# A change to a kernel

A Trainium2 kernel in Tile for eight cores. Each change is traced through the code before it is run; then its result is given, and at the end why.

## The inputs

From the reference program:

~~~python
D_MODEL = 1024
BATCH = 1
SEQ = 1024
DEPTH = 2
N_MIXERS = 2
N_POOL_LAYERS = (DEPTH + 1) // 2
N_MLSTM_LAYERS = DEPTH // 2
POOL_WINDOWS = (2, 4, 8, 16)
N_POOL_GROUPS = len(POOL_WINDOWS)
POOL_GROUP_DIM = D_MODEL // N_POOL_GROUPS
N_HEADS = 4
DV = D_MODEL // N_HEADS
DQK = DV // 2
CHUNK = 64
QK_W = N_HEADS * DQK
V_W = N_HEADS * DV
MLSTM_IN_W = 2 * QK_W + 2 * V_W + 2 * N_HEADS
D_FF = int(math.ceil(8 * D_MODEL / 3 / 256) * 256)
EPS = 1e-6
kernel_name = "hybrid_pool_mlstm_swiglu_trunk"
_drawn_inputs = setup_float32
def setup_float32(seed: int = 0) -> dict:
    key = jax.random.key(0)
    ks = jax.random.split(key, 16)
    f32 = jnp.float32
    nrm = lambda k, shape, s: jax.random.normal(k, shape, f32) * s
    fgate_bias = jnp.linspace(3.0, 6.0, N_HEADS, dtype=f32)
    gate_bias = jnp.concatenate([
        nrm(ks[6], (N_MLSTM_LAYERS, N_HEADS), 0.1),
        fgate_bias[None, :] + nrm(ks[7], (N_MLSTM_LAYERS, N_HEADS), 0.1)], axis=-1)
    return {
        "x": nrm(ks[0], (BATCH, SEQ, D_MODEL), 1.0),
        "pool_norm": 1.0 + nrm(ks[1], (N_POOL_LAYERS, D_MODEL), 0.02),
        "pool_w": nrm(ks[2], (N_POOL_LAYERS, N_POOL_GROUPS, POOL_GROUP_DIM, POOL_GROUP_DIM), POOL_GROUP_DIM ** -0.5),
        "pool_scale": 0.5 + nrm(ks[3], (N_POOL_LAYERS, D_MODEL), 0.05),
        "mlstm_norm": 1.0 + nrm(ks[4], (N_MLSTM_LAYERS, D_MODEL), 0.02),
        "mlstm_w_in": nrm(ks[5], (N_MLSTM_LAYERS, D_MODEL, MLSTM_IN_W), D_MODEL ** -0.5),
        "mlstm_gate_bias": gate_bias,
        "mlstm_head_norm": 1.0 + nrm(ks[8], (N_MLSTM_LAYERS, V_W), 0.02),
        "mlstm_w_out": nrm(ks[9], (N_MLSTM_LAYERS, V_W, D_MODEL), V_W ** -0.5),
        "ffn_norm": 1.0 + nrm(ks[10], (DEPTH, D_MODEL), 0.02),
        "ffn_w_in": nrm(ks[11], (DEPTH, D_MODEL, 2 * D_FF), D_MODEL ** -0.5),
        "ffn_w_out": nrm(ks[12], (DEPTH, D_FF, D_MODEL), D_FF ** -0.5),
        "final_norm": 1.0 + nrm(ks[13], (D_MODEL,), 0.02),
    }
def setup_float32(seed=0):
    import zlib
    import numpy as np
    out = dict(_drawn_inputs(seed))
    spreads = {}
    factors = {'pool_norm': 4.416, 'mlstm_norm': 3.206, 'mlstm_head_norm': 6.903, 'final_norm': 2.741}
    for name, (base, spread) in spreads.items():
        noise = np.random.default_rng([zlib.crc32(name.encode()), seed]).standard_normal(out[name].shape)
        drawn = base * np.exp(spread * noise) if base else spread * noise
        out[name] = __import__('jax').numpy.asarray(drawn.astype(out[name].dtype))
    for name, factor in factors.items():
        out[name] = (out[name] * factor).astype(out[name].dtype)
    return out
def setup_inputs():
    return {k: jnp.asarray(v).astype(jnp.bfloat16) for k, v in setup_float32(0).items()}
~~~

## The kernel

This version passes the check below. Parts that the changes do not touch are left out, as marked.

~~~python
import numpy as np
import ml_dtypes
import concourse.bass as bass
from concourse import mybir
from concourse.libnrt import (
    PhysicalAddress,
    get_dma_mask_from_physical,
    logical_to_physical_core_id,
)
F32 = mybir.dt.float32
BF16 = mybir.dt.bfloat16
ACTF = mybir.ActivationFunctionType
ALU = mybir.AluOpType
AX = mybir.AxisListType
POOL = mybir.EngineType.Pool
D = 1024
KB = 8
T = 256
DFF = 2816
FH = DFF // 2
NF = FH // 128
WINS = (2, 4, 8, 16)
EPS = 1e-6
BIG = 1e30
LNEXP = "natural_log_exp_and_others"
CHUNKS = ((0, 2), (2, 3), (5, 3), (8, 3))
GROUPS = [list(range(8))]
def input_shard_spec():
    return {
        "mlstm_w_out": (None, "hbm", None),
        "mlstm_head_norm": (None, "hbm"),
    }
# ... lines 33 to 51 left out
def _coef_tables():
    tab = np.zeros((4, 16), np.float32)
    for p in range(4):
        for k in range(3):
            j = p ^ (k + 1)
            for k2 in range(3):
                l = p ^ (k2 + 1)
                tab[p, k * 3 + k2] = 1.0 if (j < p and j <= l < p) else 0.0
            tab[p, 9 + k] = 1.0 if j < p else 0.0
            tab[p, 12 + k] = 0.0 if j < p else -BIG
    return tab
def _bounce(phys, dst):
    pa = PhysicalAddress.from_phys(dst)
    return pa, get_dma_mask_from_physical(phys, dst)
def kernel(tc, ins, outs):
# ... lines 67 to 85 left out
    with ExitStack() as es:
        es.enter_context(tc.manual_schedule(engines={mybir.EngineType.PE, mybir.EngineType.Activation, mybir.EngineType.DVE}))
        const = es.enter_context(tc.tile_pool(name="const", bufs=1))
        wpool = es.enter_context(tc.tile_pool(name="wts", bufs=1))
        act_p = es.enter_context(tc.tile_pool(name="acts", bufs=1))
        work = es.enter_context(tc.tile_pool(name="work", bufs=3))
        ps = es.enter_context(tc.tile_pool(name="psum", bufs=1, space=bass.MemoryType.PSUM))
        def bank(dt=F32):
            return ps.tile([128, 512 if dt == F32 else 1024], dt, name="bank", tag="bank", bufs=8)
        SYNC = mybir.DependencyInfo(mybir.DependencyClass.Sync, mybir.DependencyReason.DATA)
        x = ins["x"]
        identb = const.tile([128, 128], BF16, name="identb")
        xh = act_p.tile([128, D], BF16, name="xh", tag="vt")
        xb = act_p.tile([128, 2, D], BF16, name="xb", tag="og")
        band = act_p.tile([128, 4, 144], BF16, name="band", tag="gT")
        band1 = act_p.tile([128, 4, 128], BF16, name="band1", tag="kw")
        bandh = const.tile([128, 4, 16], BF16, name="bandh")
        vrow = const.tile([8, 128], BF16, name="vrow")
        vrowf = const.tile([16, 128], BF16, name="vrowf")
        pw = wpool.tile([128, 4, 2, 256], BF16, name="pw", tag="pw")
        vrow2 = const.tile([12, 128], BF16, name="vrow2")
        vsrc = ((vrow, 0, "pool_norm", 8), (vrowf, 0, "ffn_norm", 16), (vrow2, 0, "mlstm_norm", 8), (vrow2, 8, "mlstm_head_norm", 4))
        def vload(eng, i):
            t_, r0, nm, n = vsrc[i]
            eng.dma_start(t_[r0 : r0 + n, :], ins[nm][:, :].rearrange("l (r c) -> (l r) c", c=128))
        pws = ins["pool_w"][0].rearrange("g (cb p) d -> p g cb d", p=128)
        pws_ = act_p.tile([128, 4, 2, 256], BF16, name="pws", tag="fin")
        sbc = act_p.tile([128, D], BF16, name="sbc", tag="fsb")
        srow = const.tile([1, D], BF16, name="srow")
        ones1 = const.tile([128, 128], BF16, name="ones1")
        nc.vector.memset(ones1[:], 1.0)
        wrm = const.tile([128, 512], BF16, name="wrm")
# ... lines 118 to 134 left out
        def wload(dst, src):
            depth = depth_now[0]
            inst = nc.sync.dma_start(dst, src)
            if len(loads) >= depth:
                tc.add_manual_dep(inst.ins, loads[-depth].ins.name, SYNC, reason="few loads in flight")
            loads.append(inst)
# ... lines 141 to 145 left out
        def load_later(n, after):
            for i in range(n):
                wload(*later.pop(0))
                if i == 0:
                    tc.add_manual_dep(loads[-1].ins, after.ins.name, SYNC, reason="exchange first")
        def load_ffn(l, small_loads=None):
            for c, (b0, nb) in enumerate(CHUNKS):
                n = nb * 128
                tg = wpool.tile([128, KB, n], BF16, name=f"wg{l}{c}", tag=f"wg{c}")
                tu = wpool.tile([128, KB, n], BF16, name=f"wu{l}{c}", tag=f"wu{c}")
# ... lines 156 to 166 left out
            for c, (b0, nb) in enumerate(CHUNKS):
                t_ = wo[l][c] = wpool.tile([128, nb, D], BF16, name=f"wo{l}{c}", tag=f"wo{c}")
# ... lines 169 to 173 left out
        def queue_out1():
            for w in range(2):
                off = par * FH if w == 0 else FH - par * FH
                for c, (b0, nb) in enumerate(CHUNKS):
                    src = w_out[1, bass.ds(off + b0 * 128, nb * 128), bass.ds(par * 512, 512)].rearrange("(fb p) d -> p fb d", p=128)
                    later.append((wo[1][c][:, :, w * 512 : (w + 1) * 512], src))
        wm = ins["mlstm_w_in"]
        wgt = wpool.tile([128, KB, 4], BF16, name="wgt")
        tabs = const.tile([128, 3, 128], F32, name="tabs")
        tri, maskbig, identf = tabs[:, 0, :], tabs[:, 1, :], tabs[:, 2, :]
        gb = const.tile([128, 4], BF16, name="gb")
        coef = const.tile([128, 16], F32, name="coef")
        gfin = const.tile([128, 512], BF16, name="gfin")
        def cols(off, n):
            return wm[0, :, bass.ds(off, n)].rearrange("(kb p) n -> p kb n", p=128)
        def small_loads():
            vload(nc.sync, 2)
            vload(nc.sync, 3)
            nc.sync.dma_start(tabs[:], tab_d[:, :].rearrange("p (a t) -> p a t", a=3))
            nc.sync.dma_start(gb[:, 0:2], ins["mlstm_gate_bias"][0, bass.ds(par * 2, 2)].partition_broadcast(128))
            nc.sync.dma_start(gb[:, 2:4], ins["mlstm_gate_bias"][0, bass.ds(par * 2 + 4, 2)].partition_broadcast(128))
            nc.sync.dma_start(coef[:], coef_d[bass.ds(pr, 1), :].flatten().partition_broadcast(128))
        load_ffn(0, small_loads)
        depth_now[0] = 3
        wkq = wpool.tile([128, KB, 512], BF16, name="wkq", tag="wkq")
        wk, wq = wkq[:, :, 0:256], wkq[:, :, 256:512]
        wvo = wpool.tile([128, KB, 1024], BF16, name="wvo", tag="wvo")
        wv, wog = wvo[:, :, 0:512], wvo[:, :, 512:1024]
        wmo = wpool.tile([128, 4, D], BF16, name="wmo")
# ... lines 203 to 218 left out
        ssq = const.tile([128, 4], F32, name="ssq")
        nc.vector.memset(ssq[:], 1.0)
        epsb = const.tile([128, 1], F32, name="epsb")
        nc.vector.memset(epsb[:], EPS)
        lneps = const.tile([128, 1], F32, name="lneps")
        nc.vector.memset(lneps[:], float(np.log(EPS)))
        ones_d = const.tile([128, 128], BF16, name="ones_d")
        nc.vector.memset(ones_d[:], 1.0 / D)
        ones_h = const.tile([128, 128], BF16, name="ones_h")
        nc.vector.memset(ones_h[:], 1.0 / 256)
        onesf = const.tile([128, 128], F32, name="onesf")
        nc.vector.memset(onesf[:], 1.0)
        zer = const.tile([128, 128], F32, name="zer")
        nc.vector.memset(zer[:], 0.0)
        def keep_warm(n):
            wps = bank()
            for _ in range(n):
                nc.tensor.matmul(wps[:], lhsT=ones1[:], rhs=wrm[:], start=True, stop=True)
        keep_warm(10)
        junk = [act_p.tile([128, 512], BF16, name=f"junk{i}", tag=("yo", "yo1")[i]) for i in range(2)]
        ssv = const.tile([128, 4], F32, name="ssv")
        nc.vector.memset(ssv[:], 1.0)
        rs = const.tile([128, 4], F32, name="rs")
        def ssq_split(src, np_, c):
            nc.scalar.activation(junk[0][0:np_, :], src[:, 0:512], ACTF.Square, accum_out=ssq[0:np_, c : c + 1])
            nc.vector.scalar_tensor_tensor(
                junk[1][0:np_, :], src[:, 512:D], 1.0, src[:, 512:D], op0=ALU.mult, op1=ALU.mult, accum_out=ssv[0:np_, c : c + 1]
            )
        def rstd_small(dst, src):
            nc.scalar.activation(dst, src, ACTF.Ln, scale=1.0 / D, bias=epsb[:])
            nc.scalar.activation(dst, dst, ACTF.Exp, scale=-0.5)
        def transposes(b):
            xp = bank(BF16)
            for j in range(KB):
                nc.tensor.transpose(xp[:, j * 128 : (j + 1) * 128], xb[:, b, j * 128 : (j + 1) * 128], identb[:])
            return xp
# ... lines 255 to 270 left out
        vec = const.tile([128, 24], F32, name="vec")
        vec2 = const.tile([128, 12], F32, name="vec2")
# ... lines 273 to 280 left out
        bs0 = act_p.tile([128, 4, 144], BF16, name="bs0", tag="qI")
        bs1 = const.tile([128, 4, 128], BF16, name="bs1")
        bsh = const.tile([128, 4, 16], BF16, name="bsh")
# ... lines 284 to 287 left out
        g_pool, g_ml, g_f = vec[:, 0:8], vec2[:, 0:8], (vec[:, 8:16], vec[:, 16:24])
        hn = vec2[:, 8:12]
        HS = (slice(0, 128), slice(128, 256))
        ALLT = slice(0, T)
        hT = act_p.tile([128, KB, T], F32, name="hT", tag="hT")
        pooled = act_p.tile([128, KB, T], BF16, name="pooled", tag="sb")
# ... lines 294 to 308 left out
        def square(src, n):
            sq = work.tile([128, 512], BF16, name="sq", tag="sq", bufs=4)
            sq = sq[:, 0 : n * 128].rearrange("p (j t) -> p j t", j=n)
            nc.scalar.activation(sq, src, ACTF.Square)
            return sq
        def norm_mm(sqp, sqs, n0, n1):
            n = n1 - n0
            for jj in range(n):
                nc.tensor.matmul(sqp, lhsT=ones_d[:], rhs=sqs[:, jj, :], start=n0 + jj == 0, stop=n0 + jj == KB - 1)
        def rstd(sqp, n):
            rb = work.tile([128, n], F32, name="rb", tag=f"rb{n}", bufs=2)
            nc.scalar.activation(rb[:], sqp, ACTF.Ln, bias=epsb[:])
            nc.scalar.activation(rb[:], rb[:], ACTF.Exp, scale=-0.5)
            return rb
        def scale_h(xn, gv, rb, hs):
            for j in range(KB):
                nc.vector.scalar_tensor_tensor(
                    xn[:, j, hs], hT[:, j, hs], gv[:, j : j + 1], rb[:], op0=ALU.mult, op1=ALU.mult
                )
        sqs = []
        def pool_mix(g):
# ... lines 330 to 338 left out
            sq = work.tile([128, 512], BF16, name="sq", tag="sq", bufs=4)
# ... lines 340 to 342 left out
            sqs.append(sqv)
        def norm_half(r, hf, xn, gv, between=None):
            sqp = bank()
            for p, (a, b) in enumerate(PCS):
                norm_mm(sqp[:, 0:128], r[p], a, b)
            if between:
                between()
            rb = rstd(sqp[:, 0:128], 128)
            scale_h(xn, gv, rb, HS[hf])
        xn0 = act_p.tile([128, KB, T], BF16, name="xn0", tag="xn")
        a0 = act_p.tile([128, NF, T], BF16, name="a0", tag="ffa")
# ... lines 354 to 369 left out
        def ffn0_act(gu, f):
            sg = work.tile([128, T], F32, name="sg", tag="sg", bufs=2)
            nc.scalar.activation(sg[:], gu[:, 0:T], ACTF.Silu)
            nc.vector.tensor_tensor(a0[:, f, :], gu[:, T : 2 * T], sg[:], op=ALU.mult)
# ... lines 374 to 390 left out
        for hf in range(2):
            scale_h(xn0, g_f[0], rstd(sqp0[hf][:, 0:128], 128), HS[hf])
        gus = {}
        sb = act_p.tile([128, 2, 1024], BF16, name="sb", tag="sb")
        rv0 = act_p.tile([128, 2, 1024], BF16, name="rv0", tag="rv0")
        rv1 = act_p.tile([128, 2, 1024], BF16, name="rv1", tag="rv1")
        rcv = act_p.tile([128, 3, 2, 260], BF16, name="rcv")
        scv = act_p.tile([128, 3, 4], F32, name="scv")
        def pair_send(cc, pieces):
            for arm in tc.SwitchCoreId([POOL], n=128):
                dst = arm.pa.phys ^ 1
                assert dst == logical_to_physical_core_id(arm.logical ^ 1, 0, trn_type="TRN2")
                pa, mask = _bounce(arm.pa.phys, dst)
                inc = bin(mask).count("1")
                for rv_, sd, sem in pieces:
                    sd = sd(arm.logical % 2) if callable(sd) else sd
                    rv_ = rv_(arm.logical % 2) if callable(rv_) else rv_
                    cc.remote_dma(rv_, sd, remote_sem=sem, pid=pa.pnc, routing_id=pa.rid, dma_engine_mask=mask)
            return inc
        def quad_send(cc, pieces):
            for arm in tc.SwitchCoreId([POOL], n=128):
                dsts = [logical_to_physical_core_id(arm.logical ^ (2 * (k + 1)), 0, trn_type="TRN2") for k in range(3)]
                order = sorted(range(3), key=lambda k: bin(get_dma_mask_from_physical(arm.pa.phys, dsts[k])).count("1"))
                masks, taken = {}, 0
                for k in order:
                    m = get_dma_mask_from_physical(arm.pa.phys, dsts[k])
                    free = [e for e in range(16) if (m & ~taken) >> e & 1][:4]
# ... lines 418 to 420 left out
                for src, dst, sem in pieces:
                    transfers = []
                    for k in range(3):
                        pa, _ = _bounce(arm.pa.phys, dsts[k])
                        transfers.append(
                            bass.RemoteDMATransfer(
                                dma_engine_mask=masks[k],
# ... lines 428 to 435 left out
        PCS = ((0, 4), (4, 6), (6, 8))
        def hview(t_, hf, p):
            a, b = PCS[p]
            return t_[:, hf, a * 128 : b * 128]
        gT = act_p.tile([128, 4, T], BF16, name="gT", tag="gT")
        sent = [None]
        def out_half(mm, hf, hooks={}, defer=False):
            hs = HS[hf]
            adds = []
            for a, b in PCS:
                op = bank()
                if mm is None:
                    if a in hooks:
                        hooks[a]()
                    for blk in range(4):
                        for j in range(a, b):
                            nc.tensor.matmul(
                                op[:, (j - a) * 128 : (j - a + 1) * 128],
                                lhsT=wmo[:, blk, j * 128 : (j + 1) * 128],
                                rhs=gT[:, blk, hs],
                                start=blk == 0 and j == a,
                                stop=blk == 3,
                                skip_group_check=True,
                            )
                else:
                    for j in range(a, b):
                        if j in hooks:
                            hooks[j]()
                        mm(j, op[:, (j - a) * 128 : (j - a + 1) * 128], hs)
                n = (b - a) * 128
                if b in hooks and b == KB:
                    hooks[b]()
                sent[0] = nc.scalar.copy(sb[:, hf, a * 128 : b * 128], op[:, 0:n])
                if b == KB and b + 1 in hooks:
                    hooks[b + 1]()
                adds.append((hT[:, a:b, hs], op[:, 0:n].rearrange("p (j t) -> p j t", j=b - a)))
                if a == 0 or b == KB or not defer:
                    for hq, o in adds:
                        nc.vector.tensor_tensor(hq, hq, o, op=ALU.add)
                    adds = []
        def send_half(cc, rv, hf, sems):
            inc = pair_send(cc, [(hview(rv, hf, p), hview(sb, hf, p), sems[hf * 3 + p]) for p in range(3)])
            for p in range(3):
                cc.wait_inc(sems[hf * 3 + p], inc, acquire=[hview(rv, hf, p)])
        r0_add = [None]
        def recv_piece(rv, hf, p, dve=False):
            a, b = PCS[p]
            hq = hT[:, a:b, HS[hf]]
            r0_add[0] = nc.vector.tensor_tensor(hq, hq, hview(rv, hf, p).rearrange("p (j t) -> p j t", j=b - a), op=ALU.add)
            if not dve:
                return square(hq, b - a)
            sq = work.tile([128, 512], BF16, name="sq", tag="sq", bufs=4)
            sq = sq[:, 0 : (b - a) * 128].rearrange("p (j t) -> p j t", j=b - a)
            nc.vector.tensor_tensor(sq, hq, hq, op=ALU.mult)
            return sq
        def recv_half(rv, hf, dve=False):
            return [recv_piece(rv, hf, p, dve and p == 2) for p in range(3)]
        shared = [rv0[:], rv1[:], rcv[:], scv[:]]
        with tc.collective(replica_groups=GROUPS, shared_outs=shared, sems=15, alternate_barrier_sems=True) as cc:
            for f in range(2):
# ... lines 496 to 500 left out
            for f in range(2, NF):
                gus[f] = bank()
                ffn0_mm(gus, (f,), ALLT, False)
                ffn0_act(gus[f], f)
            nc.scalar.preload_act_table_set(LNEXP)
            def mm_ffn0(j, o, hs):
                for c, (b0, nb) in enumerate(CHUNKS):
                    for i in range(nb):
                        f = b0 + i
                        nc.tensor.matmul(
                            o, lhsT=wo[0][c][:, i, j * 128 : (j + 1) * 128], rhs=a0[:, f, hs], start=f == 0, stop=f == NF - 1
                        )
            xm = act_p.tile([128, KB, T], BF16, name="xm", tag="xn")
# ... lines 514 to 527 left out
            gt = work.tile([128, 2, 4], F32, name="gt", bufs=1)
            lf = work.tile([128, 3, 2], F32, name="lf", bufs=1)
            atok = work.tile([128, 2, 2], F32, name="atok", bufs=1)
            Ml = work.tile([128, 2, T], F32, name="Ml", bufs=1)
            kT = act_p.tile([128, 2, T], BF16, name="kT")
            qT = act_p.tile([128, 2, T], BF16, name="qT")
            vt = act_p.tile([128, 2, 512], BF16, name="vt", tag="vt")
            og = act_p.tile([128, 2, 4, 128], F32, name="og", tag="og")
            gps = {}
            def gates_mm(tb, vp=None):
                gp = gps[tb] = bank()
                for k in range(KB):
                    nc.tensor.matmul(gp[:, 0:4], lhsT=xm[:, k, HS[tb]], rhs=wgt[:, k, :], start=k == 0, stop=k == KB - 1)
                    if vp is not None:
                        nc.tensor.matmul(vp[:], lhsT=xm[:, k, HS[tb]], rhs=wv[:, k, :], start=k == 0, stop=k == KB - 1)
            e1 = work.tile([128, 2, 2], F32, name="e1", bufs=1)
            def gates_a(tb):
                nc.vector.tensor_tensor(gt[:, tb, :], gps[tb][:, 0:4], gb[:], op=ALU.add)
                ft = gt[:, tb, 2:4]
                nc.vector.scalar_tensor_tensor(e1[:, tb], ft, -1.0, ft, op0=ALU.mult, op1=ALU.min)
                nc.scalar.activation(e1[:, tb], e1[:, tb], ACTF.Exp)
                nc.scalar.activation(e1[:, tb], e1[:, tb], ACTF.Ln, bias=1.0)
            def gates_b(tb):
                for i in ((2,) if tb else (0, 1)):
                    nc.vector.scalar_tensor_tensor(lf[:, i, :], gt[:, tb, 2:4], 0.0, e1[:, tb], op0=ALU.min, op1=ALU.subtract)
            def v_mm(tb, vp, k0, k1):
                for k in range(k0, k1):
                    nc.tensor.matmul(vp[:], lhsT=xm[:, k, HS[tb]], rhs=wv[:, k, :], start=k == 0, stop=k == KB - 1)
                if k1 == KB:
                    for h in range(2):
                        nc.scalar.copy(vt[:, tb, h * 256 : (h + 1) * 256], vp[:, h * 256 : (h + 1) * 256])
            def cums(tb):
                o = gps[tb][:, 8:10]
                if tb:
                    nc.tensor.matmul(gps[tb][:, 8:14], lhsT=onesf[:], rhs=lf[:].rearrange("p a h -> p (a h)"), start=True, stop=False, skip_group_check=True)
                nc.tensor.matmul(o, lhsT=tri, rhs=lf[:, tb * 2, :], start=tb == 0, stop=True, skip_group_check=True)
                nc.vector.tensor_tensor(atok[:, tb, :], gt[:, tb, 0:2], o, op=ALU.subtract)
                if tb:
                    nc.vector.tensor_reduce(sc[:, 0:2], gps[tb][:, 10:14].rearrange("p (a h) -> p h a", a=2), axis=AX.X, op=ALU.add)
            def bcast_b(tb, bv):
                for h in range(2):
                    if tb:
                        nc.tensor.matmul(bv[:, h, :], lhsT=lf[:, 0, h : h + 1].to_broadcast([128, 128]), rhs=onesf[:], start=True, stop=False)
                    nc.tensor.matmul(bv[:, h, :], lhsT=lf[:, tb * 2, h : h + 1].to_broadcast([128, 128]), rhs=tri, start=tb == 0, stop=True)
            def bcast_a(tb, bv, heads=(0, 1)):
                for h in heads:
                    nc.tensor.matmul(bv[:, h, :], lhsT=atok[:, tb, h : h + 1].to_broadcast([128, 128]), rhs=identf, start=True, stop=True)
            def scan_a(tb, bv, heads=(0, 1)):
                for h in heads:
                    init = Ml[:, h, 127:128] if tb else -BIG
                    nc.vector.tensor_tensor_scan(Ml[:, h, HS[tb]], bv[:, h, :], zer[:], init, op0=ALU.max, op1=ALU.add)
            def halves(bb):
                return bb[:].rearrange("p (a h t) -> p a h t", a=2, h=2)
            def proj_T(w, nb, hs):
                o = bank()
                for b in range(nb):
                    for k in range(KB):
                        nc.tensor.matmul(
                            o[:, b * 128 : (b + 1) * 128], lhsT=w[:, k, b * 128 : (b + 1) * 128], rhs=xm[:, k, hs], start=k == 0, stop=k == KB - 1
                        )
                return o[:, 0 : nb * 128].rearrange("p (b t) -> p b t", b=nb)
            def proj_k(tb):
                o = proj_T(wk, 2, HS[tb])
                nc.vector.tensor_copy(kT[:, :, HS[tb]], o)
            def proj_q(tb):
                o = proj_T(wq, 2, HS[tb])
                nc.scalar.activation(qT[:, :, HS[tb]], o, ACTF.Copy, scale=float(128**-0.5))
            def q_mm(o, b, tb=1):
                for k in range(KB):
                    nc.tensor.matmul(
                        o[:, b * 128 : (b + 1) * 128], lhsT=wq[:, k, b * 128 : (b + 1) * 128], rhs=xm[:, k, HS[tb]], start=k == 0, stop=k == KB - 1, skip_group_check=True
                    )
            def q_out(o, tb):
                nc.scalar.activation(qT[:, :, HS[tb]], o[:, 0:256].rearrange("p (b t) -> p b t", b=2), ACTF.Copy, scale=float(128**-0.5))
            def scale_wmo(b):
                if b:
                    nc.gpsimd.tensor_scalar(wmo[:, b], wmo[:, b], hn[:, b : b + 1], None, op0=ALU.mult)
                else:
                    nc.scalar.activation(wmo[:, b], wmo[:, b], ACTF.Copy, scale=hn[:, b : b + 1])
            def gate_ln(tb):
                nc.scalar.activation(og[:, tb], og[:, tb], ACTF.Ln, bias=1.0)
                nc.scalar.activation(og[:, tb], og[:, tb], ACTF.Exp, scale=-1.0)
            def op_mm(o, tb, b0, b1, k0=0, k1=KB):
                for b in range(b0, b1):
                    for k in range(k0, k1):
                        nc.tensor.matmul(
                            o[:, b * 128 : (b + 1) * 128], lhsT=wog[:, k, b * 128 : (b + 1) * 128], rhs=xm[:, k, HS[tb]], start=k == 0, stop=k == KB - 1, skip_group_check=True
                        )
            sc = act_p.tile([128, 4], F32, name="sc")
# ... lines 617 to 643 left out
            def q_part(k0, k1):
                for k in range(k0, k1):
                    nc.tensor.matmul(
                        qp0[:, 128:256], lhsT=wq[:, k, 128:256], rhs=xm[:, k, HS[0]], start=k == 0, stop=k == KB - 1, skip_group_check=True
                    )
# ... lines 649 to 653 left out
            amx = work.tile([128, 2], F32, name="amx", bufs=1)
# ... lines 655 to 667 left out
            nam = work.tile([128, 2], F32, name="nam", bufs=1)
            nc.vector.tensor_scalar(nam[:], sc[:, 2:4], -1.0, None, op0=ALU.mult)
            wst = work.tile([128, 2, 2], F32, name="wst", bufs=1)
# ... lines 671 to 674 left out
            A0 = work.tile([128, 2, 128], F32, name="A0", bufs=1)
# ... lines 676 to 679 left out
            kw = act_p.tile([128, 2, 2, 128], BF16, name="kw", tag="kw")
# ... lines 681 to 687 left out
            A1 = work.tile([128, 2, 2, 128], F32, name="A1", bufs=1)
            scan_a(1, bav[0], (0,))
            msg = act_p.tile([128, 2, 260], BF16, name="msg")
# ... lines 691 to 708 left out
            gat0 = wpool.tile([128, 2, 8, 131], F32, name="gat0", tag="wvo")
            gat1 = [wpool.tile([128, 8, 131], F32, name="gat10", tag="wkq")]
            a1r = act_p.tile([128, 2, NF, 128], BF16, name="a1r", tag="a1r")
            for t_ in (a1r, gat1[0], gat0):
                ms_ = nc.gpsimd.memset(t_[:], 0.0)
                tc.add_manual_dep(ms_.ins, msg_done.ins.name, SYNC, reason="message first")
            btot = scv[:, :, 0:2].rearrange("p k h -> p h k")
            amax = scv[:, :, 2:4].rearrange("p k h -> p h k")
            e4 = work.tile([128, 2, 4], F32, name="e4", bufs=1)
            pr4 = work.tile([128, 2, 4, 3], F32, name="pr4", bufs=1)
# ... lines 719 to 724 left out
            am4 = work.tile([128, 2, 4], F32, name="am4", bufs=1)
# ... lines 726 to 729 left out
            mprev = work.tile([128, 2], F32, name="mprev", bufs=1)
            nc.vector.tensor_reduce(mprev[:], e4[:], axis=AX.X, op=ALU.max)
            nc.vector.tensor_tensor(e4[:], e4[:], mprev[:].unsqueeze(2).to_broadcast([128, 2, 4]), op=ALU.subtract)
            cf = work.tile([128, 2, 4], F32, name="cf", bufs=1)
            nc.scalar.activation(cf[:], e4[:], ACTF.Exp)
            dn = work.tile([128, 2, T], F32, name="dn", bufs=1)
            dp = work.tile([128, 2, T], F32, name="dp", bufs=1)
            cM = act_p.tile([128, 2, T], BF16, name="cM")
            inter = act_p.tile([128, 2, T], BF16, name="inter")
            qb = act_p.tile([128, 2, T], BF16, name="qb")
            em = work.tile([128, 2, T], F32, name="em", bufs=1)
            qI = act_p.tile([128, 2, 3, T], BF16, name="qI", tag="qI")
            qS = act_p.tile([128, 2, T], BF16, name="qS")
            P0 = act_p.tile([128, 2, 128], BF16, name="P0")
            P1 = act_p.tile([128, 2, 2, 128], BF16, name="P1")
            Ss = {}
            def decay_dp(hf):
                hs = HS[hf]
                eng = nc.gpsimd if hf else nc.vector
                for h in range(2):
                    eng.tensor_scalar(dp[:, h, hs], Ml[:, h, hs], mprev[:, h : h + 1], 0.0, op0=ALU.subtract, op1=ALU.max)
            def decay_in(hf):
                decay_dp(hf)
                nc.scalar.activation(inter[:, :, HS[hf]], dp[:, :, HS[hf]], ACTF.Exp, scale=-1.0)
            def decay_dn(hf, heads=(0, 1)):
                hs = HS[hf]
                for h in heads:
                    nc.vector.tensor_scalar(dn[:, h, hs], Ml[:, h, hs], mprev[:, h : h + 1], 0.0, op0=ALU.subtract, op1=ALU.min)
            def decay(hf):
                decay_dn(hf)
                nc.scalar.activation(cM[:, :, HS[hf]], dn[:, :, HS[hf]], ACTF.Exp)
            def decay_ex(hf):
                nc.scalar.activation(cM[:, :, HS[hf]], dn[:, :, HS[hf]], ACTF.Exp)
                nc.scalar.activation(inter[:, :, HS[hf]], dp[:, :, HS[hf]], ACTF.Exp, scale=-1.0)
            def scale_s(hf):
                hs = HS[hf]
                nc.vector.tensor_tensor(qS[:, :, hs], qT[:, :, hs], cM[:, :, hs], op=ALU.mult)
            def scores(hf):
                hs = HS[hf]
                S = Ss[hf] = bank()
                nb = hf + 1
                for h in range(2):
                    for tb in range(nb):
                        i = h * nb + tb
                        nc.tensor.matmul(S[:, i * 128 : (i + 1) * 128], lhsT=kT[:, h, HS[tb]], rhs=qS[:, h, hs], start=True, stop=True)
            def weigh(hf):
                if hf:
                    nc.vector.tensor_tensor(P1[:].rearrange("p h b t -> p (h b t)"), Ss[1][:], A1[:].rearrange("p h b t -> p (h b t)"), op=ALU.mult)
                else:
                    nc.vector.tensor_tensor(P0[:].rearrange("p h t -> p (h t)"), Ss[0][:, 0:256], A0[:].rearrange("p h t -> p (h t)"), op=ALU.mult)
            def emax_in(hf, bv, heads=(0, 1)):
                hs = HS[hf]
                for h in heads:
                    nc.vector.scalar_tensor_tensor(em[:, h, hs], Ml[:, h, hs], mprev[:, h : h + 1], bv[:, h, :], op0=ALU.max, op1=ALU.add)
            def emax_ex(hf):
                hs = HS[hf]
                nc.scalar.activation(em[:, :, hs], em[:, :, hs], ACTF.Exp, bias=lneps[:], scale=-2.0)
            def scale_k(hf, k0, k1, a0_, a1_, b0=0, b1=0):
                hs = HS[hf]
                for k in range(b0, b1):
                    nc.scalar.activation(qI[:, 0, k, hs], qb[:, 0, hs], ACTF.Copy, scale=cf[:, 0, k : k + 1])
                for k in range(k0, k1):
                    nc.vector.tensor_scalar(qI[:, 0, k, hs], qb[:, 0, hs], cf[:, 0, k : k + 1], None, op0=ALU.mult)
                for k in range(a0_, a1_):
                    nc.scalar.activation(qI[:, 1, k, hs], qb[:, 1, hs], ACTF.Copy, scale=cf[:, 1, k : k + 1])
            def numden(hf):
                hs = HS[hf]
                nds = [bank(), bank()]
                P = lambda h: [P1[:, h, 0, :], P1[:, h, 1, :]] if hf else [P0[:, h, :]]
                for h in range(2):
                    nd = nds[h]
                    for tb, p_ in enumerate(P(h)):
                        for dv in range(2):
                            nc.tensor.matmul(
                                nd[:, dv * 128 : (dv + 1) * 128], lhsT=vt[:, tb, h * 256 + dv * 128 : h * 256 + (dv + 1) * 128], rhs=p_, start=dv + tb == 0, stop=False, skip_group_check=True
                            )
                        nc.tensor.matmul(nd[:, 256:384], lhsT=ones1[:], rhs=p_, start=False, stop=False, skip_group_check=True)
                for h in range(2):
                    nd = nds[h]
                    for k in range(3):
                        q_ = qI[:, h, k, hs]
                        for dv in range(2):
                            nc.tensor.matmul(
                                nd[:, dv * 128 : (dv + 1) * 128], lhsT=rcv[:, k, h, dv * 128 : (dv + 1) * 128], rhs=q_, start=False, stop=k == 2, skip_group_check=True
                            )
                        nc.tensor.matmul(
                            nd[:, 256:384], lhsT=rcv[:, k, h, 256:257].to_broadcast([128, 128]), rhs=q_, start=False, stop=k == 2, skip_group_check=True
                        )
                return nds
            def post_sq(nds, h):
                sqn = work.tile([128, 512], BF16, name="sqn", tag="sq", bufs=4)
                nc.scalar.activation(sqn[:, 0:256], nds[h][:, 0:256], ACTF.Square)
                return sqn
            def post_den(nds, h):
                d2 = work.tile([128, 128], F32, name="d2", tag="d2", bufs=4)
                nc.scalar.activation(d2[:], nds[h][:, 256:384], ACTF.Square, scale=float(EPS**0.5))
                return d2
            def post_ms(ms, sqn, h):
                for dv in range(2):
                    nc.tensor.matmul(
                        ms[:, h * 128 : (h + 1) * 128], lhsT=ones_h[:], rhs=sqn[:, dv * 128 : (dv + 1) * 128], start=dv == 0, stop=dv == 1, skip_group_check=True
                    )
            nos = [work.tile([128, 512], F32, name=f"no{i}", tag=("no", "dn")[i], bufs=1) for i in range(2)]
            def post_max(hf, d2s, h):
                nc.vector.tensor_tensor(d2s[h][:], d2s[h][:], em[:, h, HS[hf]], op=ALU.max)
            def post_no(hf, nds, h):
                nc.vector.tensor_tensor(
                    nos[hf][:, h * 256 : (h + 1) * 256], nds[h][:, 0:256], og[:, hf, h * 2 : h * 2 + 2].rearrange("p b t -> p (b t)"), op=ALU.mult
                )
            def post_r1(d2s, ms, h):
                nc.vector.tensor_tensor(d2s[h][:], d2s[h][:], ms[:, h * 128 : (h + 1) * 128], op=ALU.add)
                nc.scalar.activation(d2s[h][:], d2s[h][:], ACTF.Ln)
            def post_r2(d2s, h):
                nc.scalar.activation(d2s[h][:], d2s[h][:], ACTF.Exp, scale=-0.5)
            def post_r(d2s, ms):
                for h in range(2):
                    post_r1(d2s, ms, h)
                for h in range(2):
                    post_r2(d2s, h)
            def post_c(hf, d2s, heads=(0, 1)):
                for h in heads:
                    nc.vector.tensor_tensor(
                        gT[:, h * 2 : h * 2 + 2, HS[hf]],
                        nos[hf][:, h * 256 : (h + 1) * 256].rearrange("p (v t) -> p v t", v=2),
                        d2s[h][:].unsqueeze(1).to_broadcast([128, 2, 128]),
                        op=ALU.mult,
                    )
            decay(0)
# ... lines 858 to 862 left out
            emax_in(0, halves(bb0)[:, 0], (0,))
            nc.vector.tensor_tensor(qb[:, :, HS[0]], qT[:, :, HS[0]], inter[:, :, HS[0]], op=ALU.mult)
            weigh(0)
            scale_k(0, 0, 3, 0, 3)
            emax_in(0, halves(bb0)[:, 0], (1,))
            emax_ex(0)
            nd0 = numden(0)
            scan_a(1, bav[1], (1,))
            def a1_args(h, tb):
                if tb:
                    nc.vector.scalar_tensor_tensor(A1[:, h, 1, :], Ml[:, h, HS[1]], atok[:, 1, h : h + 1], maskbig, op0=ALU.subtract, op1=ALU.max)
                else:
                    nc.gpsimd.tensor_scalar(A1[:, h, 0, :], Ml[:, h, HS[1]], atok[:, 0, h : h + 1], 0.0, op0=ALU.subtract, op1=ALU.max)
            sq0 = [None, None]
            d20 = [None, None]
            ms0 = [bank(), bank()]
            for h in range(2):
# ... lines 880 to 899 left out
            post_c(0, d20, (1,))
            nc.scalar.activation(inter[:, :, HS[1]], dp[:, :, HS[1]], ACTF.Exp, scale=-1.0)
            decay(1)
            nc.scalar.activation(A1[:], A1[:], ACTF.Exp, scale=-1.0)
            nc.vector.tensor_tensor(qb[:, :, HS[1]], qT[:, :, HS[1]], inter[:, :, HS[1]], op=ALU.mult)
            scale_k(1, 0, 2, 0, 0)
            scale_s(1)
            scale_k(1, 2, 3, 0, 0)
            op1 = op1b[:].rearrange("p (b t) -> p b t", b=4)
            xn1 = act_p.tile([128, KB, T], BF16, name="xn1", tag="xn")
            out_half(None, 0, {8: lambda: scores(1), 9: lambda: weigh(1)}, True)
            send_half(cc, rv1, 0, cc.sems[6:12])
            scale_k(1, 0, 0, 0, 3)
            bb1 = bank()
            bcast_b(1, halves(bb1)[:, 0])
            nd1 = numden(1)
            r0 = recv_half(rv1, 0, True)
            emax_in(1, halves(bb1)[:, 0])
            ms1 = bank()
            norm_half(r0, 0, xn1, g_f[1])
            sq1 = [post_sq(nd1, h) for h in range(2)]
            load_later(5, r0_add[0])
            hb = wpool.tile([128, 4, T], BF16, name="hb", tag="pw")
            nc.gpsimd.tensor_copy(hb[:, :, HS[0]], hT[:, bass.ds(par * 4, 4), HS[0]])
            FS = list(range(0, NF, 2))
            a1 = act_p.tile([128, 2, NF, 128], BF16, name="a1", tag="ffa")
            def in_mm(tb, f0):
                gu = bank()
                n = min(2, NF - f0)
                for k in range(KB):
                    for f in range(f0, f0 + n):
                        c, i = fblk[f]
                        for half in range(2):
                            o = gu[:, half * 256 + (f - f0) * 128 : half * 256 + (f - f0 + 1) * 128]
                            nc.tensor.matmul(
                                o,
                                lhsT=wi[1][c][half][:, k, i * 128 : (i + 1) * 128],
                                rhs=xn1[:, k, HS[tb]],
                                start=k == 0 and half == 0 and f == f0,
                                stop=k == KB - 1,
                                skip_group_check=True,
                            )
                return gu, n
            def in_act(tb, f0, gu, n):
                sg = work.tile([128, T], F32, name="sg", tag="sg", bufs=2)
                nc.scalar.activation(sg[:, 0 : n * 128], gu[:, 0 : n * 128], ACTF.Silu)
                v = lambda ap: ap.rearrange("p (a t) -> p a t", a=n)
                nc.vector.tensor_tensor(a1[:, tb, f0 : f0 + n, :], v(gu[:, 256 : 256 + n * 128]), v(sg[:, 0 : n * 128]), op=ALU.mult)
            g0 = in_mm(0, 0)
            nc.scalar.activation(og[:, 1], op1, ACTF.Exp, scale=-1.0)
            emax_ex(1)
            d21 = [post_den(nd1, h) for h in range(2)]
            gate_ln(1)
            for h in range(2):
# ... lines 954 to 956 left out
            for h in range(2):
                post_no(1, nd1, h)
            post_c(1, d21)
            g1 = in_mm(0, 2)
            out_half(None, 1)
            send_half(cc, rv1, 1, cc.sems[6:12])
            load_later(len(later), sent[0])
            in_act(0, 0, *g0)
            in_act(0, 2, *g1)
        gat1.append(act_p.tile([128, 8, 131], F32, name="gat11", tag="og"))
        nc.gpsimd.memset(gat1[1][:], 0.0)
        gat = [[gat0[:, 0], gat0[:, 1]], [gat1[0][:], gat1[1][:]]]
        fy = act_p.tile([128, 2, 2, 131], F32, name="fy")
        nc.gpsimd.memset(fy[:, 0, 1, 130:131], 0.0)
        fout = act_p.tile([128, 4, D], BF16, name="fout", tag="hT")
        fss = work.tile([128, 2, 4], F32, name="fss", bufs=1)
        PIECES = ((0, 4), (4, 8), (8, NF))
        def a_send(cc, tb, i):
            f0, f1 = PIECES[i]
            sem = cc.sems[tb * 3 + i]
            inc = pair_send(cc, [(a1r[:, tb, f0:f1, :], a1[:, tb, f0:f1, :], sem)])
            cc.wait_inc(sem, inc, acquire=[a1r[:, tb, f0:f1, :]])
        def fo_view(fo, tb, q, c0, c1):
            if tb and q:
                return fo[q + c0 // 128][:, 0 : c1 - c0]
            return fo[q][:, c0:c1]
        def out_res(tb, fo):
            for q in range(2):
                for jj in range(2):
                    nc.tensor.matmul(
                        fo_view(fo, tb, q, jj * 128, (jj + 1) * 128),
                        lhsT=hb[:, q * 2 + jj, HS[tb]],
                        rhs=identb[:],
                        start=jj == 0 or (tb == 1 and q == 1),
                        stop=False,
                        skip_group_check=True,
                    )
        def out_mm(tb, fo, w, q, src, c0=0, c1=256):
            for f, (c, i) in enumerate(fblk):
                nc.tensor.matmul(
                    fo_view(fo, tb, q, c0, c1),
                    lhsT=src[:, tb, f, :],
                    rhs=wo[1][c][:, i, w * 512 + q * 256 + c0 : w * 512 + q * 256 + c1],
                    start=False,
                    stop=w == 1 and f == NF - 1,
                    skip_group_check=True,
                )
        def evict(tb, fo, q, c0=0, c1=256):
            junk = work.tile([128, 512], BF16, name="fsq", tag="sq", bufs=4)
            o = fo_view(fo, tb, q, c0, c1)
            col = 128 + q + c0 // 128
            nc.scalar.activation(junk[:, 0 : c1 - c0], o, ACTF.Square, accum_out=fy[:, tb, 1, col : col + 1])
            nc.vector.tensor_tensor(fy[:, tb, q, c0 // 2 : c1 // 2].bitcast(BF16), o, gfin[:, q * 256 + c0 : q * 256 + c1], op=ALU.mult)
# ... lines 1010 to 1022 left out
        def g_wait(cc, tb):
            for arm in tc.SwitchCoreId([POOL], n=512):
                if arm.logical % 8 == 0:
                    cc.wait_inc(cc.sems[6 + tb], 8 * 2 * 8, acquire=[gat0[:]] if tb == 0 else [gat1[0][:], gat1[1][:]])
        def final(tb):
            g = [gat[tb][q][:, :, 0:128].bitcast(BF16).rearrange("p (s w) c -> p s w c", w=2) for q in range(2)]
# ... lines 1029 to 1053 left out
            def out_block(tb):
                fo = [bank() for _ in range(2 + tb)]
                parts = [[(0, 256)], [(0, 128), (128, 256)] if tb else [(0, 256)]]
                out_res(tb, fo)
                for q in range(2):
                    for c0, c1 in parts[q]:
                        out_mm(tb, fo, 0, q, a1, c0, c1)
                for q in range(2):
                    for c0, c1 in parts[q]:
                        out_mm(tb, fo, 1, q, a1r, c0, c1)
                        evict(tb, fo, q, c0, c1)
                g_send(cc, tb)
# ... lines 1066 to 1077 left out
~~~

## The check

Each version is built for the chip and then run in the instruction-level simulator with its race detector on. The run must end, and the outputs must be finite and agree with the reference within bounds. A version can fail by a data race, a semaphore race, a deadlock, NaN or inf, wrong values, a read of memory that it has not written, or a refusal by the build. The simulator fills memory that was never written with NaN and refuses most reads of bytes that still belong to an earlier tile. Tile gives a tile its slot at its first write; tiles of one tag take their slots in the order in which the code first writes them, while other ready work may be reordered; a deadlock over slots is found when the kernel is built.

## Change 1, to the kernel above

~~~diff
--- before.py
+++ after.py
@@ -444,16 +444,19 @@
             adds = []
             for a, b in PCS:
                 op = bank()
+                ops = [op]
                 if mm is None:
+                    if b - a == 4:
+                        ops.append(bank())
                     if a in hooks:
                         hooks[a]()
                     for blk in range(4):
                         for j in range(a, b):
                             nc.tensor.matmul(
-                                op[:, (j - a) * 128 : (j - a + 1) * 128],
+                                ops[(j - a) // 2][:, (j - a) % 2 * 128 : ((j - a) % 2 + 1) * 128],
                                 lhsT=wmo[:, blk, j * 128 : (j + 1) * 128],
                                 rhs=gT[:, blk, hs],
-                                start=blk == 0 and j == a,
+                                start=blk == 0 and (j - a) % 2 == 0,
                                 stop=blk == 3,
                                 skip_group_check=True,
                             )
@@ -465,10 +468,14 @@
                 n = (b - a) * 128
                 if b in hooks and b == KB:
                     hooks[b]()
-                sent[0] = nc.scalar.copy(sb[:, hf, a * 128 : b * 128], op[:, 0:n])
+                w = n // len(ops)
+                for i, o in enumerate(ops):
+                    sent[0] = nc.scalar.copy(sb[:, hf, a * 128 + i * w : a * 128 + (i + 1) * w], o[:, 0:w])
                 if b == KB and b + 1 in hooks:
                     hooks[b + 1]()
-                adds.append((hT[:, a:b, hs], op[:, 0:n].rearrange("p (j t) -> p j t", j=b - a)))
+                jw = w // 128
+                for i, o in enumerate(ops):
+                    adds.append((hT[:, a + i * jw : a + (i + 1) * jw, hs], o[:, 0:w].rearrange("p (j t) -> p j t", j=jw)))
                 if a == 0 or b == KB or not defer:
                     for hq, o in adds:
                         nc.vector.tensor_tensor(hq, hq, o, op=ALU.add)
@@ -792,30 +799,35 @@
                     nc.vector.tensor_scalar(qI[:, 0, k, hs], qb[:, 0, hs], cf[:, 0, k : k + 1], None, op0=ALU.mult)
                 for k in range(a0_, a1_):
                     nc.scalar.activation(qI[:, 1, k, hs], qb[:, 1, hs], ACTF.Copy, scale=cf[:, 1, k : k + 1])
-            def numden(hf):
-                hs = HS[hf]
+            def numden(hf, state_first=False):
                 nds = [bank(), bank()]
+                order = (nd_state, nd_local) if state_first else (nd_local, nd_state)
+                order[0](hf, nds, True, False)
+                if not state_first:
+                    order[1](hf, nds, False, True)
+                return nds
+            def nd_local(hf, nds, first, last):
                 P = lambda h: [P1[:, h, 0, :], P1[:, h, 1, :]] if hf else [P0[:, h, :]]
                 for h in range(2):
-                    nd = nds[h]
                     for tb, p_ in enumerate(P(h)):
+                        end = last and tb == hf
                         for dv in range(2):
                             nc.tensor.matmul(
-                                nd[:, dv * 128 : (dv + 1) * 128], lhsT=vt[:, tb, h * 256 + dv * 128 : h * 256 + (dv + 1) * 128], rhs=p_, start=dv + tb == 0, stop=False, skip_group_check=True
+                                nds[h][:, dv * 128 : (dv + 1) * 128], lhsT=vt[:, tb, h * 256 + dv * 128 : h * 256 + (dv + 1) * 128], rhs=p_, start=first and dv + tb == 0, stop=end, skip_group_check=True
                             )
-                        nc.tensor.matmul(nd[:, 256:384], lhsT=ones1[:], rhs=p_, start=False, stop=False, skip_group_check=True)
+                        nc.tensor.matmul(nds[h][:, 256:384], lhsT=ones1[:], rhs=p_, start=False, stop=end, skip_group_check=True)
+            def nd_state(hf, nds, first, last):
                 for h in range(2):
-                    nd = nds[h]
                     for k in range(3):
-                        q_ = qI[:, h, k, hs]
+                        q_ = qI[:, h, k, HS[hf]]
+                        end = last and k == 2
                         for dv in range(2):
                             nc.tensor.matmul(
-                                nd[:, dv * 128 : (dv + 1) * 128], lhsT=rcv[:, k, h, dv * 128 : (dv + 1) * 128], rhs=q_, start=False, stop=k == 2, skip_group_check=True
+                                nds[h][:, dv * 128 : (dv + 1) * 128], lhsT=rcv[:, k, h, dv * 128 : (dv + 1) * 128], rhs=q_, start=first and dv + k == 0, stop=end, skip_group_check=True
                             )
                         nc.tensor.matmul(
-                            nd[:, 256:384], lhsT=rcv[:, k, h, 256:257].to_broadcast([128, 128]), rhs=q_, start=False, stop=k == 2, skip_group_check=True
+                            nds[h][:, 256:384], lhsT=rcv[:, k, h, 256:257].to_broadcast([128, 128]), rhs=q_, start=False, stop=end, skip_group_check=True
                         )
-                return nds
             def post_sq(nds, h):
                 sqn = work.tile([128, 512], BF16, name="sqn", tag="sq", bufs=4)
                 nc.scalar.activation(sqn[:, 0:256], nds[h][:, 0:256], ACTF.Square)
@@ -900,23 +912,31 @@
             post_c(0, d20, (1,))
             nc.scalar.activation(inter[:, :, HS[1]], dp[:, :, HS[1]], ACTF.Exp, scale=-1.0)
             decay(1)
-            nc.scalar.activation(A1[:], A1[:], ACTF.Exp, scale=-1.0)
+            scale_k(1, 0, 0, 2, 3)
             nc.vector.tensor_tensor(qb[:, :, HS[1]], qT[:, :, HS[1]], inter[:, :, HS[1]], op=ALU.mult)
             scale_k(1, 0, 2, 0, 0)
             scale_s(1)
             scale_k(1, 2, 3, 0, 0)
+            for k in range(2):
+                nc.vector.tensor_scalar(qI[:, 1, k, HS[1]], qb[:, 1, HS[1]], cf[:, 1, k : k + 1], None, op0=ALU.mult)
             op1 = op1b[:].rearrange("p (b t) -> p b t", b=4)
             xn1 = act_p.tile([128, KB, T], BF16, name="xn1", tag="xn")
-            out_half(None, 0, {8: lambda: scores(1), 9: lambda: weigh(1)}, True)
+            out_half(None, 0)
             send_half(cc, rv1, 0, cc.sems[6:12])
-            scale_k(1, 0, 0, 0, 3)
+            nd1 = numden(1, True)
+            scores(1)
             bb1 = bank()
             bcast_b(1, halves(bb1)[:, 0])
-            nd1 = numden(1)
+            nc.scalar.activation(A1[:], A1[:], ACTF.Exp, scale=-1.0)
+            nc.scalar.activation(og[:, 1], op1, ACTF.Exp, scale=-1.0)
             r0 = recv_half(rv1, 0, True)
-            emax_in(1, halves(bb1)[:, 0])
             ms1 = bank()
-            norm_half(r0, 0, xn1, g_f[1])
+            def local1():
+                weigh(1)
+                nd_local(1, nd1, False, True)
+                emax_in(1, halves(bb1)[:, 0], (0,))
+            norm_half(r0, 0, xn1, g_f[1], local1)
+            emax_in(1, halves(bb1)[:, 0], (1,))
             sq1 = [post_sq(nd1, h) for h in range(2)]
             load_later(5, r0_add[0])
             hb = wpool.tile([128, 4, T], BF16, name="hb", tag="pw")
@@ -946,7 +966,6 @@
                 v = lambda ap: ap.rearrange("p (a t) -> p a t", a=n)
                 nc.vector.tensor_tensor(a1[:, tb, f0 : f0 + n, :], v(gu[:, 256 : 256 + n * 128]), v(sg[:, 0 : n * 128]), op=ALU.mult)
             g0 = in_mm(0, 0)
-            nc.scalar.activation(og[:, 1], op1, ACTF.Exp, scale=-1.0)
             emax_ex(1)
             d21 = [post_den(nd1, h) for h in range(2)]
             gate_ln(1)
~~~

### Trace

1. The diff, hunk by hunk.
 - `out_half`, matmuls: for `wmo`, the 4-block piece uses two `bank` tiles instead of one, with new column indices and `start` condition.
 - `out_half`, evacuation: the copy to `sb` and the add into `hT` loop over `ops`, with width `w`.
 - `numden`: split into `nd_local` (`P0`/`P1`, `vt`, `ones1`) and `nd_state` (`rcv`, `qI`), with a selectable order on two `bank` tiles.
 - After `decay(1)`: the exp of `A1` leaves. `scale_k(1, 0, 0, 2, 3)` takes its place, and two DVE writes of `qI[:, 1, k]` are added.
 - Second-half sequence: hooks and `defer` go. `numden(1, True)`, `scores(1)`, `bb1`, the `A1` exp, the `og` exp, `local1` and a split `emax_in` follow.
 - After `in_mm(0, 0)`: the old `og` exp is removed.

2. `out_half` indices. For PCS (0, 4), `b - a` is 4, so `ops` has two tiles.
 - j=0 writes `ops[0]` columns 0:128 with start at blk 0. j=1 writes `ops[0]` 128:256 without start. j=2 writes `ops[1]` 0:128 with start. j=3 writes `ops[1]` 128:256 without.
 - For (4, 6), j=4 and 5 give `(j - a) // 2` = 0, columns 0:128 and 128:256. (6, 8) is alike.
 - Does j=1 without a start add onto stale data? The Trainium skill's PSUM page says `first_mm` clears the bits of the whole 2 KiB bank in the written quadrants. j=0 writes all 128 partitions and is issued first, so j=1 overwrites at blk 0 and accumulates for blk 1 to 3.

3. `out_half` evacuation. For the first piece n=512, so w=256 and jw=2. The copies cover `sb` 0:256 and 256:512, and the adds cover `hT` 0:2 and 2:4. For the others w=256, with one copy each. When `mm` is given, `ops=[op]` and w=n, as before. `sent[0]` is the last copy, at PCS (6, 8). The full `sb` range is written, so `send_half` sends written bytes.

4. `numden`. With hf=0 the default runs `nd_local(first=True, last=False)`: start at tb=0, dv=0. `nd_state(False, True)` then stops at k=2, which is the old sequence.
 - With hf=1 and `state_first`, `nd_state` starts at k=0, dv=0; dv=1 and the 256:384 columns find cleared bits and overwrite.
 - k=1 and 2 accumulate. `nd_local(1, nd1, False, True)` adds tb=0 and 1, with end at tb=1.
 - Between them PE writes only other tiles (S, `bb1`, `sqp`), whose slots differ while `nd1` is live. Every column gets its six `rcv` or `P1` terms. The accumulation holds.

5. Slots of `bank`, 8 in all. `op1b` is still held when `out_half(None, 0)` starts. That call takes 4, `nd1` 2, S 1: eight.
 - `bb1` is a ninth. Does it wait for something behind it? The first `out_half` tile is freed by its ACT copy and DVE add, which stand ahead of the receive work and do not need `bb1`. No cycle.
 - `op1b` is freed by the moved `og` exp, before ACT reaches the squares of `recv_half`.
 - At `norm_half`: `nd1`, S, `bb1`, `sqp` make five. S goes at `weigh(1)`, `bb1` after the second `emax_in`.
 - Around `in_mm(0, 2)`: by then `post_no` has been written for `nd1`. At `out_half(None, 1)` two `in_mm` tiles plus four fit.

6. Moved readers. `A1` is exponentiated after `scores(1)` and read in `weigh(1)`, inside `local1`, later in the code. `weigh(1)` writes `P1` before `nd_local` reads it. `emax_in` for heads 0 and 1 both precede `emax_ex(1)`. `og[:, 1]` is exponentiated before `gate_ln(1)`. These orders hold.

7. The `qI` operands of `nd_state(1)`. Head 0, k=0,1,2: DVE, by `scale_k(1, 0, 2, 0, 0)` and `scale_k(1, 2, 3, 0, 0)`. Head 1, k=0,1: the new DVE loop. Head 1, k=2: `scale_k(1, 0, 0, 2, 3)`. All six slices have a writer. Does each writer have its source `qb[:, h, HS[1]]` ready?

8. The new call stands directly after `decay(1)`. Running it: `range(b0, b1)` = range(0, 0), empty; `range(k0, k1)` = range(0, 0), empty; `range(a0_, a1_)` = range(2, 3), one trip, k=2. It issues
 `nc.scalar.activation(qI[:, 1, k, hs], qb[:, 1, hs], ACTF.Copy, scale=cf[:, 1, k : k + 1])` with hs = 128:256.
 The writer of those bytes is the next line, `nc.vector.tensor_tensor(qb[:, :, HS[1]], ...)`. In the old code the ACT part for head 1 came after that line, following `out_half`.

9. Was `qb[:, 1, 128:256]` written earlier? `qb` is `act_p.tile([128, 2, T], BF16, name="qb")`, with its own default tag and one buffer. The printed earlier write is `qb[:, :, HS[0]]`, columns 0:128 only. A second-half product needs `inter[:, :, HS[1]]`, whose exp is printed just before `decay(1)`. Lines 880 to 899 are left out, but the passing code makes this product in the printed line, so nothing shown fills those bytes sooner.

10. Can scheduling turn the order round? Dependencies follow code order, so the early ACT read and the later DVE write form a write-after-read: the write waits for the read. ACT and DVE are under `manual_schedule` too. No edge makes the read wait for the product, and the ordered pair is no race. The slot exists because columns 0:128 were written first, so the read reaches 128 columns of memory that nothing has written.

11. What follows: the bytes hold the NaN fill. If that read were let through, NaN times `cf` would go to `qI[:, 1, 2, 128:256]`, and `nd_state` would multiply it into all of `nd1[1]`; even a zero in `rcv` would not remove it. `post_no` then carries it into `gT`.

12. Forecast. The bank split, reordered accumulation, slot count and moved exps close on printed lines. One fault is certain on every schedule and on every core: `scale_k(1, 0, 0, 2, 3)` reads the second half of `qb` for head 1 before its only printed write. The read of never-written memory comes first, and NaN in later values would only be its consequence. The version should fail with that read.

Verdict before the run: it reads memory that it has not written, or goes out of bounds (chance of passing: 4 in 100).

### Result

The version read memory that it had not written, or went out of bounds.

~~~text
concourse.bass_interp.WorkerFailure: Worker process crashed during simulation: 1 (exit code 1), 2 (exit code 1), 3 (exit code 1), 4 (exit code 1), 5 (exit code 1), 6 (exit code 1), 7 (exit code 1), 8 (exit code 1)
Worker 1 raised RuntimeError: Attempt to read data for sbuf tensor qb_2368 (id: 134) accessed memory that's uninitialized
(The other workers' errors are in this exception's `raised`, and on stderr.)
~~~

## Trying a fix

Step 8 of the trace found this fault: tensor `qb_2368` (id 134) in worker 1's message is `qb`, read by the added `scale_k(1, 0, 0, 2, 3)` before its `HS[1]` product. The call has to follow that product; the added DVE loop already does.

~~~diff
--- before.py
+++ after.py
@@ -913,6 +913,6 @@
             nc.scalar.activation(inter[:, :, HS[1]], dp[:, :, HS[1]], ACTF.Exp, scale=-1.0)
             decay(1)
+            nc.vector.tensor_tensor(qb[:, :, HS[1]], qT[:, :, HS[1]], inter[:, :, HS[1]], op=ALU.mult)
             scale_k(1, 0, 0, 2, 3)
-            nc.vector.tensor_tensor(qb[:, :, HS[1]], qT[:, :, HS[1]], inter[:, :, HS[1]], op=ALU.mult)
             scale_k(1, 0, 2, 0, 0)
             scale_s(1)
~~~

The ScalarE call now depends on the vector product that fills both heads of `qb[:, :, HS[1]]`. That product needs only `qT` and `inter`, so no cycle arises. The swap adds no tile. A second fault could still appear in the reordered PSUM work, yet eight banks suffice: `bb1` takes a slot freed by `out_half`, whose copy and add stand earlier. Left-out lines keep some doubt. Chance of passing: 88 in 100.

The patched version passed the check.

The pass confirms that the call, placed after the product, reads only written bytes of `qb`; the patched version was not run on a chip. It cures the fault. The added order is the one dependency that the product requires: the early start of this copy is given up, and the rest of change 1 stays. No run tested the bank split or the reordered accumulation alone, so neither is proven by itself.

## Why change 1 failed

The rule that decides is the check's own: most reads of memory that nothing has written are refused, this ScalarE copy's among them. Dependencies follow the order in which the code is written, so a read written first gets no edge from a later write. Before the change, `scale_k(1, 0, 0, 0, 3)` stood after the product, and that order protected all three copies.

A chip would be harmed (not run): the code order gives head 1 a factor that is not yet computed, and `nd_state` multiplies it into `nd1`.

The trace in hindsight. Right outcome, by the right cause. Steps 8 to 10 decided it.

Step 4 is false at "its six `rcv` or `P1` terms": in the second half each column gets five, three from `rcv` (k = 0, 1, 2) and two from `P1` (tb = 0, 1). The slip does not touch the cause. Step 11 is loose at "`post_no` then carries it into `gT`": `post_no` writes `nos[1]`, and `post_c` writes `gT` from it. Step 5's count holds: `out_half(None, 0)` takes four tiles, `op1b` one, `nd1` two and S one, which is eight, so `bb1` is the ninth allocation, and tiles of `out_half` can be freed for it.

Steps 5 and 9 touched left-out lines: `op1b`'s allocation and lines 880 to 899. The result settles the doubt of step 9 about an earlier writer. The patched version's pass supports steps 2 to 6, apart from that count in step 4, in the simulator only and taken together.

To carry over. When a call that hides its reads behind range arguments is moved up, expand the ranges and check that every slice it reads, the half and head included, is written by a line above its new place.
